# A change to a kernel

A Trainium2 kernel in Tile. Each change is traced through the code before it is run; then its result is given, and at the end why.

## The inputs

From the reference program:

~~~python
D_MODEL = 1024
BATCH = 1
SEQ = 1024
DEPTH = 2
DEC_BATCH = 8
DEC_SEQ = 1
PAST_LEN = 8192
PAGE_SIZE = 128
H_RET = 4
RET_DK = 128
RET_DV = 128
RET_W = H_RET * RET_DV
RET_CHUNK = 128
GM_GROUPS = 4
GM_CH = 128
GM_W = GM_GROUPS * GM_CH
GMLP_CHUNK = 128
MIX_W = RET_W + GM_W
IN_W = 4 * RET_W + 2 * GM_W
D_FF = 2048
CONV_W = 3
ROPE_BASE = 10000.0
EPS = 1e-6
kernel_name = "hybrid_retention_gmlp_convffn_step"
_drawn_inputs = setup_inputs
def setup_inputs(seed: int = 0) -> dict:
    key = jax.random.key(seed)
    ks = jax.random.split(key, 24)
    def nrm(k, shape, s):
        return jax.random.normal(k, shape, jnp.float32) * s
    D = D_MODEL
    return {
        "x_prompt": nrm(ks[0], (BATCH, SEQ, D), 1.0),
        "x_sample": nrm(ks[1], (DEC_BATCH, DEC_SEQ, D), 1.0),
        "state_ret": nrm(ks[2], (DEPTH, DEC_BATCH, H_RET, RET_DK, RET_DV), 0.5),
        "state_conv": nrm(ks[3], (DEPTH, DEC_BATCH, CONV_W - 1, 2 * D_FF), 1.0),
        "c_prompt": nrm(ks[4], (BATCH, D), 1.0),
        "c_sample": nrm(ks[5], (DEC_BATCH, D), 1.0),
        "w_ada": nrm(ks[6], (DEPTH, D, 6 * D), D ** -0.5),
        "b_ada": nrm(ks[7], (DEPTH, 6 * D), 0.01),
        "g_mix": 1.0 + nrm(ks[8], (DEPTH, D), 0.01),
        "w_in": nrm(ks[9], (DEPTH, D, IN_W), D ** -0.5),
        "ret_gn_gain": 1.0 + nrm(ks[10], (DEPTH, RET_W), 0.01),
        "gmlp_ln_gain": 1.0 + nrm(ks[11], (DEPTH, GM_W), 0.01),
        "w_s": nrm(ks[12], (DEPTH, GM_GROUPS, GMLP_CHUNK, GMLP_CHUNK), GMLP_CHUNK ** -0.5),
        "b_s": 1.0 + nrm(ks[13], (DEPTH, GM_GROUPS, GMLP_CHUNK), 0.1),
        "w_out": nrm(ks[14], (DEPTH, MIX_W, D), MIX_W ** -0.5),
        "g_ffn": 1.0 + nrm(ks[15], (DEPTH, D), 0.01),
        "w_up": nrm(ks[16], (DEPTH, D, 2 * D_FF), D ** -0.5),
        "conv_w": nrm(ks[17], (DEPTH, CONV_W, 2 * D_FF), CONV_W ** -0.5),
        "conv_b": nrm(ks[18], (DEPTH, 2 * D_FF), 0.01),
        "w_down": nrm(ks[19], (DEPTH, D_FF, D), D_FF ** -0.5),
        "g_final": 1.0 + nrm(ks[20], (D,), 0.01),
    }
def setup_inputs(seed=0):
    import zlib
    import numpy as np
    out = dict(_drawn_inputs(seed))
    spreads = {}
    factors = {'g_mix': 5.33,
     'ret_gn_gain': 8.0,
     'gmlp_ln_gain': 5.633,
     'g_ffn': 5.493,
     'conv_b': 7.856,
     'g_final': 5.91}
    for name, (base, spread) in spreads.items():
        noise = np.random.default_rng([zlib.crc32(name.encode()), seed]).standard_normal(out[name].shape)
        drawn = base * np.exp(spread * noise) if base else spread * noise
        out[name] = __import__('jax').numpy.asarray(drawn.astype(out[name].dtype))
    for name, factor in factors.items():
        out[name] = (out[name] * factor).astype(out[name].dtype)
    return out
~~~

## The kernel

This version passes the check below. Parts that the changes do not touch are left out, as marked.

~~~python
from contextlib import ExitStack
import concourse.bass as bass
import concourse.tile as tile
from concourse import mybir
from concourse._compat import with_exitstack
F32 = mybir.dt.float32
F32R = mybir.dt.float32r
I32 = mybir.dt.int32
ACTF = mybir.ActivationFunctionType
ALU = mybir.AluOpType
AX = mybir.AxisListType
DEPTH = 2
D = 1024
SEQ = 1024
NB = 8
T = SEQ + NB
CW = 344
NC3 = 3
KT = 8
DFF = 2048
EPS = 1e-6
PAST = 8192
SLOT = T + 2
NSLOT = 22
QW = CW // 4
RS = 64.0 / 9.0
GAMMA = [1.0 - 2.0 ** (-5.0 - h) for h in range(4)]
P_GMIX, P_GFFN, P_GN, P_LN, P_CW, P_CB, P_ADA, P_W00, P_B0, NPAR = 0, 8, 16, 20, 24, 120, 152, 200, 204, 208
OUT_GROUPS = ((0, 1, 4), (5, 2), (3, 6, 7))
DOWN_GROUPS = ((0, 1), (2, 3), (4, 5), (6, 7), (8, 9, 10), (11, 12), (13, 14, 15))
DOWN_AFTER = {2: 0, 4: 1, 6: 2, 8: 3, 11: 4, 15: 5}
GROUPS3 = ((0, 1, 2), (3, 4, 5), (6, 7))
POOL_LO = (0, 2, 3, 5, 6)
ORDER = (2, 0, 1)
RAW = 2
P0 = ()
ADA = (1, 0, 2, 3, 4, 5)
DBG = False
Y1, Y2 = 5.0, 4.0
Y3, Y4, Y5, Y6 = 3.0, 2.0, 4.0, 4.0
KB = 1.31
class Task:
    def __init__(self, gen, after, prio):
        self.gen, self.after, self.prio = gen, after, prio
        self.ready, self.done = 0, False
class Side:
    def __init__(self):
        self.q, self.now = [], 0
    def add(self, gen, after=(), prio=1):
        t = Task(gen, tuple(after), prio)
        i = 0
        while i < len(self.q) and self.q[i].prio <= prio:
            i += 1
        self.q.insert(i, t)
        return t
    def tick(self, us):
        self.now += us
        for t in self.q:
            if t.ready <= self.now and all(a.done for a in t.after):
                try:
                    t.ready = self.now + (next(t.gen) or 1.0)
                except StopIteration:
                    t.done = True
                    self.q.remove(t)
                break
    def drain(self, *tasks):
        if DBG: print("drain at", round(self.now), [(str(t.gen).split()[2], round(t.ready - self.now, 1)) for t in tasks if not t.done])
        while not all(t.done for t in tasks):
            self.tick(0.5)
@with_exitstack
def tile_hybrid_decoder_step(
    ctx: ExitStack, tc: tile.TileContext,
    xT, cT, w_in, w_out, w_up, w_down, w_ada, s_ret, s_conv, wsT, bs, par, gfin,
    rope, cmask, cdec, ident_d, eye8_d,
    yT, acol_o, ncs0_o, rp_o, rs_o, vr_o,
):
    nc = tc.nc
    cp = ctx.enter_context(tc.tile_pool(name="const", bufs=1))
    lp = ctx.enter_context(tc.tile_pool(name="layer", bufs=1))
    tp = ctx.enter_context(tc.tile_pool(name="slots", bufs=NSLOT))
    sp = ctx.enter_context(tc.tile_pool(name="small", bufs=2))
    pb = ctx.enter_context(tc.tile_pool(name="pbig", bufs=2, space=bass.MemoryType.PSUM))
    pq = ctx.enter_context(tc.tile_pool(name="pside", bufs=2, space=bass.MemoryType.PSUM))
    side = Side()
    count = [0]
    def slot(name, dt=F32):
        count[0] += 1
        return tp.tile([128, SLOT], dt, tag="t", name=f"{name}_{count[0]}")
    def big():
        count[0] += 1
        return pb.tile([128, NC3, 512], F32, tag="big", name=f"big_{count[0]}")
    def sps():
        count[0] += 1
        return pq.tile([128, 512], F32, tag="side", name=f"side_{count[0]}")
    def small(shape, name, bufs=2):
        count[0] += 1
        return sp.tile(shape, F32, tag=name, name=f"{name}_{count[0]}", bufs=3 if name == "tok" else bufs)
    def v3(t, off=0):
        return t[:, off:off + T].rearrange("p (c n) -> p c n", c=NC3)
    ident = cp.tile([128, 128], F32, name="ident")
    ones_m = cp.tile([128, 32], F32, name="ones_m")
    eye8 = cp.tile([8, 8], F32, name="eye8")
    qms = [cp.tile([128, 8, 32], F32, name=f"qm{i}") for i in range(1)]
    masks = cp.tile([128, 4, 128], F32, name="masks")
    dec = cp.tile([128, 16], F32, name="dec")
    pars = cp.tile([128, DEPTH, NPAR], F32, name="pars")
    gf = cp.tile([128, 8], F32, name="gf")
    X = cp.tile([128, KT, T], F32, name="X")
    XS = cp.tile([128, KT, NB], F32, name="XS")
    ACS = cp.tile([128, KT, NB], F32, name="ACS")
    Hh = cp.tile([128, KT, T + 2], F32R, name="Hh")
    Hl = cp.tile([128, KT, T + 2], F32R, name="Hl")
    Hhf = Hh.bitcast(F32)
    vrows = cp.tile([128, DEPTH, 4, NB], F32, name="vrows")
    craw = slot("craw")[:, 0:256].rearrange("p (k b) -> p k b", k=KT)
    scond = cp.tile([128, KT, 32], F32, name="scond")
    pieces, units = [], []
    for l in range(DEPTH):
        def add(*aps):
            pieces.extend(aps)
            units.append(len(aps))
        def head(h):
            return [w_in[l, m] for m in (8 + h, 4 + h, h, 12 + h)]
        def group(g):
            return [w_in[l, 20 + g], w_in[l, 16 + g]]
        def rows(w, groups):
            o = 0
            for g in groups:
                yield [w[l, o + i] for i in range(len(g))]
                o += len(g)
        out, down = list(rows(w_out, OUT_GROUPS)), list(rows(w_down, DOWN_GROUPS))
        h0 = head(0)
        add(*h0[0:2])
# ... lines 134 to 140 left out
        for p in range(16):
            if p == 0:
                add(w_up[l, 0], w_up[l, 16])
            else:
                add(w_up[l, p])
                add(w_up[l, 16 + p])
            if p in DOWN_AFTER:
                add(*down[DOWN_AFTER[p]])
        add(*down[-1])
    def split(t, n, eng=nc.vector):
        hi, lo = slot("hi", F32R), slot("lo", F32R)
        nc.scalar.activation(out=hi[:, 0:n], in_=t[:, 0:n], func=ACTF.Copy)
        eng.tensor_tensor(out=lo[:, 0:n], in0=t[:, 0:n], in1=hi.bitcast(F32)[:, 0:n], op=ALU.subtract)
        return hi, lo
    class Weights:
        def __init__(self):
            self.raw, self.split = {}, {}
            self.issued = self.done = self.n = self.unit = 0
        def issue(self, upto):
            while self.issued < min(upto, len(pieces)):
                t = slot("raw")
                nc.sync.dma_start(out=t[:, 0:1024], in_=pieces[self.issued])
                self.raw[self.issued] = t
                self.issued += 1
        def prepare(self):
            i = self.done
            self.issue(i + 1)
            self.split[i] = split(self.raw.pop(i), 1024, nc.gpsimd)
            self.done += 1
            self.issue(self.done + RAW)
        def ahead(self, keep=0):
            if self.unit < len(units) and self.done < self.n + units[self.unit] - keep:
                self.prepare()
        def get(self, lazy=0):
            k = units[self.unit]
            while self.done < self.n + k - lazy:
                self.prepare()
            r = range(self.n, self.n + k)
            self.n += k
            self.unit += 1
            return r
        def __getitem__(self, i):
            while self.done <= i:
                self.prepare()
            return self.split[i]
        def tile(self, unit, t):
            hi, lo = self[unit[t // 8]]
            c = (t % 8) * 128
            return hi[:, c:c + 128], lo[:, c:c + 128]
    W = Weights()
    def mm3(out, whi, wlo, rhi, rlo, start, stop):
        nc.tensor.matmul(out, whi, rhi, start=start, stop=False)
        nc.tensor.matmul(out, whi, rlo, start=False, stop=False)
        nc.tensor.matmul(out, wlo, rhi, start=False, stop=stop)
    def chunk(c, last=0):
        n = CW + (last if c == NC3 - 1 else 0)
        return n, slice(c * CW, c * CW + n)
    def block(ps, whi, wlo, rhi, rlo, start, stop, last=0):
        for w, r, st, sp_ in ((whi, rhi, start, False), (whi, rlo, False, False), (wlo, rhi, False, stop)):
            for c in range(NC3):
                n, s = chunk(c, last)
                nc.tensor.matmul(ps[:, c, 0:n], w, r[:, s], start=st, stop=sp_)
    def unit(evac):
        u = W.get()
        ps = big()
        for k in range(KT):
            hi, lo = W.tile(u, k)
            block(ps, hi, lo, Hh[:, k], Hl[:, k], k == 0, k == KT - 1, 2)
            if k in (2, 4, 6):
                W.ahead()
            if k < KT - 1:
                side.tick(KB)
        evac(ps)
        side.tick(KB)
    def joint(evacs, norms, order, ready):
        u = W.get()
        pss = [big(), big()]
        for o, c in enumerate(order):
            ready(c)
            n, s = chunk(c, 2)
            for i, ps in enumerate(pss):
                for k in range(KT):
                    hi, lo = W.tile(u, i * 8 + k)
                    mm3(ps[:, c, 0:n], hi, lo, Hh[:, k, s], Hl[:, k, s], k == 0, k == KT - 1)
                    side.tick(KB / 3)
            if o == 1:
                W.ahead()
        side.drain(*norms)
        for e, ps in zip(evacs, pss):
            e(ps)
    def partial(acts, gt, first):
        u = W.get(lazy=1)
        K = len(acts)
        for m in range(KT):
            ps = big()
            for k, (ah, al) in enumerate(acts):
                hi, lo = W.tile(u, m * K + k)
                block(ps, hi, lo, ah, al, k == 0, k == K - 1)
                if k < K - 1:
                    side.tick(KB)
            nc.vector.scalar_tensor_tensor(
                out=v3(X[:, m]), in0=ps[:, :, 0:CW], scalar=gt[:, m, 0:1], in1=v3(X[:, m]),
                op0=ALU.mult, op1=ALU.add)
            if first:
                nc.vector.tensor_copy(ACS[:, m], ps[:, 2, CW - NB:CW])
            else:
                nc.vector.tensor_tensor(out=ACS[:, m], in0=ps[:, 2, CW - NB:CW], in1=ACS[:, m], op=ALU.add)
            if m < 2 and W.done < u[-1] + 1:
                W.prepare()
            elif m >= 3:
                W.ahead()
            side.tick(KB)
    def rsqrt(x, y, t):
        tt, stt = nc.vector.tensor_tensor, nc.vector.scalar_tensor_tensor
        nc.vector.tensor_scalar(
            out=y.bitcast(I32), in0=x.bitcast(I32), scalar1=-0.5, scalar2=float(0x5F1FFFF9),
            op0=ALU.mult, op1=ALU.add)
        tt(out=t, in0=y, in1=y, op=ALU.mult)
        stt(out=t, in0=t, scalar=-0.703952253, in1=x, op0=ALU.mult, op1=ALU.mult)
        stt(out=y, in0=t, scalar=0.703952253 * 2.38924456, in1=y, op0=ALU.add, op1=ALU.mult)
        tt(out=t, in0=y, in1=y, op=ALU.mult)
        tt(out=t, in0=t, in1=x, op=ALU.mult)
        stt(out=t, in0=t, scalar=-10.0 / 3.0, in1=t, op0=ALU.add, op1=ALU.mult)
        stt(out=y, in0=t, scalar=5.0, in1=y, op0=ALU.add, op1=ALU.mult)
    def squares(c, ms, hold):
        n = CW if c < 2 else CW - NB
        t = v3(slot("sq"))
        nc.scalar.activation(
            out=t[:, 0:len(ms), 0:n], in_=X[:, ms[0]:ms[-1] + 1, c * CW:c * CW + n], func=ACTF.Square)
        hold.append(t)
        if len(hold) == 2:
            a, b = hold
            nc.gpsimd.tensor_tensor(out=a[:, :, 0:n], in0=a[:, :, 0:n], in1=b[:, :, 0:n], op=ALU.add)
    def inv_rms(c, hold, gate=None, y=None):
        n = CW if c < 2 else CW - NB
        a, _, d = hold
        tt = nc.vector.tensor_tensor
        tt(out=d[:, 0:2, 0:n], in0=a[:, 0:2, 0:n], in1=d[:, 0:2, 0:n], op=ALU.add)
        if c == 2:
            if gate is not None:
                g = small([128, KT, NB], "gs")
                tt(out=g, in0=ACS, in1=gate[:, :, 1:9], op=ALU.mult)
                tt(out=XS, in0=XS, in1=g, op=ALU.add)
            q = small([128, KT, NB], "gs")
            nc.scalar.activation(out=q, in_=XS, func=ACTF.Square)
        tt(out=d[:, 0, 0:n], in0=d[:, 0, 0:n], in1=d[:, 1, 0:n], op=ALU.add)
        if c == 2:
            nc.vector.tensor_reduce(
                out=a[:, 2, n:CW], in_=q.rearrange("p m b -> p b m"), axis=AX.X, op=ALU.add)
        tt(out=a[:, 2, 0:n], in0=d[:, 0, 0:n], in1=a[:, 2, 0:n], op=ALU.add)
        y1, y2 = y or (Y1, Y2)
        yield y1
        ps = sps()
        for j in range(4):
            nc.tensor.matmul(
                ps[32 * j:32 * j + 32, 0:QW], ones_m, a[:, 2, j * QW:(j + 1) * QW], start=True, stop=True,
                tile_position=(0, 32 * j))
        w = small([128, 3, QW], "rw")
        nc.vector.tensor_scalar(
            out=w[:, 0], in0=ps[:, 0:QW], scalar1=EPS * RS, scalar2=None, op0=ALU.add)
        rsqrt(w[:, 0], w[:, 1], w[:, 2])
        yield y2
        r = sps()
        for j in range(4):
            nc.tensor.matmul(
                r[:, j * QW:(j + 1) * QW], ident[:, 32 * j:32 * j + 1].to_broadcast([128, 128]), w[:, 1],
                start=True, stop=True)
        return r
    def columns(B):
        b, t = B[:, :, 0:1].to_broadcast([128, KT, 2]), slice(T, T + 2)
        nc.scalar.activation(out=Hh[:, :, t], in_=b, func=ACTF.Copy)
        nc.vector.tensor_tensor(out=Hl[:, :, t], in0=b, in1=Hhf[:, :, t], op=ALU.subtract)
    def scaled(c, ms, A, late, pool=POOL_LO):
        n = CW if c < 2 else CW - NB
        s = slice(c * CW, c * CW + n)
        t = v3(slot("nt")) if any(m in pool for m in ms) else None
        for j, m in enumerate(ms):
            a, x = A[:, m, 0:1], X[:, m, s]
            if m in pool:
                tm = t[:, j, 0:n]
                nc.scalar.activation(out=tm, in_=x, func=ACTF.Copy, scale=a)
                nc.scalar.activation(out=Hh[:, m, s], in_=tm, func=ACTF.Copy)
                nc.gpsimd.tensor_tensor(out=Hl[:, m, s], in0=tm, in1=Hhf[:, m, s], op=ALU.subtract)
            else:
                nc.scalar.activation(out=Hh[:, m, s], in_=x, func=ACTF.Copy, scale=a)
                late.append(lambda x=x, a=a, m=m: nc.vector.scalar_tensor_tensor(
                    out=Hl[:, m, s], in0=x, scalar=a, in1=Hhf[:, m, s], op0=ALU.mult, op1=ALU.subtract))
    def norm(c, hold, R, A, B, gate=None, y=None):
        n = CW if c < 2 else CW - NB
        r = yield from inv_rms(c, hold, gate, y)
        yield 0.5
        nc.scalar.activation(out=R[:, c * CW:c * CW + n], in_=r[:, 0:n], func=ACTF.Copy)
        if c == 2:
            q = small([128, KT, NB], "gs")
            ss = slice(SEQ, T)
            rb = r[:, CW - NB:CW].unsqueeze(1).to_broadcast([128, KT, NB])
            nc.vector.tensor_tensor(out=q, in0=XS, in1=rb, op=ALU.mult)
            nc.vector.tensor_tensor(out=q, in0=q, in1=A[:, :, 1:9], op=ALU.mult)
            nc.vector.tensor_tensor(out=q, in0=q, in1=B[:, :, 1:9], op=ALU.add)
            nc.scalar.activation(out=Hh[:, :, ss], in_=q, func=ACTF.Copy)
            nc.vector.tensor_tensor(out=Hl[:, :, ss], in0=q, in1=Hhf[:, :, ss], op=ALU.subtract)
    def norm_out(c, hold, g, out, gate=None):
        n = CW if c < 2 else CW - NB
        s = slice(c * CW, c * CW + n)
        r = yield from inv_rms(c, hold, gate)
        yield 1.0
        for ms in GROUPS3:
            t = v3(slot("nt"))
            for j, m in enumerate(ms):
                nc.vector.scalar_tensor_tensor(
                    out=t[:, j, 0:n], in0=X[:, m, s], scalar=g[:, m:m + 1], in1=r[:, 0:n],
                    op0=ALU.mult, op1=ALU.mult)
            nc.sync.dma_start(out=out[:, ms[0]:ms[-1] + 1, s], in_=t[:, 0:len(ms), 0:n])
            if ms[0] == 0 and c == 2:
                q = small([128, KT, NB], "gs")
                rb = r[:, CW - NB:CW].unsqueeze(1).to_broadcast([128, KT, NB])
                nc.vector.tensor_tensor(out=q, in0=XS, in1=rb, op=ALU.mult)
                nc.gpsimd.tensor_tensor(
                    out=q, in0=q, in1=g.unsqueeze(2).to_broadcast([128, KT, NB]), op=ALU.mult)
                nc.sync.dma_start(out=out[:, :, SEQ:T], in_=q)
            yield 1.0
    def rows_scale():
        R = slot("R")
        nc.gpsimd.memset(R[:, SEQ:T], 1.0)
        return R
    def final_partial(acts, gt, A, B=None, out=None):
        u = W.get(lazy=1)
        K = len(acts)
        norms = []
        R = None
        if out is None:
            R = rows_scale()
            columns(B)
        for o, c in enumerate(ORDER):
            n = CW if c < 2 else CW - NB
            s = slice(c * CW, (c + 1) * CW)
            hold, late = [], []
            for ms in GROUPS3:
                ps = big()
                for j, m in enumerate(ms):
                    for k, (ah, al) in enumerate(acts):
                        hi, lo = W.tile(u, m * K + k)
                        mm3(ps[:, j, 0:CW], hi, lo, ah[:, s], al[:, s], k == 0, k == K - 1)
                    if j < len(ms) - 1:
                        side.tick(K * KB / 3)
                for j, m in enumerate(ms):
                    xs = X[:, m, c * CW:c * CW + n]
                    nc.vector.scalar_tensor_tensor(
                        out=xs, in0=ps[:, j, 0:n], scalar=gt[:, m, 0:1], in1=xs, op0=ALU.mult, op1=ALU.add)
                if c == 2:
                    sl = slice(ms[0], ms[-1] + 1)
                    nc.vector.tensor_tensor(
                        out=ACS[:, sl], in0=ps[:, 0:len(ms), n:CW], in1=ACS[:, sl], op=ALU.add)
                while late:
                    late.pop(0)()
                if out is None:
                    scaled(c, ms, A, late)
                squares(c, ms, hold)
                if o == 0 and ms[0] == 0:
                    W[u[-1]]
                if o >= 1 and out is None:
                    W.ahead()
                side.tick(K * KB / 3)
            while late:
                late.pop(0)()
            gate = gt if c == 2 else None
            norms.append(side.add(
                norm(c, hold, R, A, B, gate) if out is None else norm_out(c, hold, A, out, gate),
                after=norms[-1:], prio=0))
        return R, norms
    class Ada:
        def __init__(self, l, mod):
            self.l, self.mod, self.raw, self.i = l, mod, {}, 0
        def issue(self, upto):
            while self.i < min(upto, 48):
                t = slot("ada")
                nc.sync.dma_start(out=t[:, 0:1024], in_=w_ada[self.l, ADA[self.i // 8], self.i % 8])
                self.raw[self.i] = t
                self.i += 1
        def part(self, p, ahead):
            mod = self.mod
            ps = sps()
            for k in range(KT):
                i = ADA.index(p) * 8 + k
                self.issue(min(i + ahead, i - k + 8))
                w = self.raw.pop(i)
                for j in range(4):
                    nc.tensor.matmul(
                        ps[32 * j:32 * j + 32, 0:256], scond[:, k, :], w[:, j * 256:(j + 1) * 256],
                        start=(k == 0), stop=(k == KT - 1), tile_position=(0, 32 * j))
                yield
            t = small([128, 256], "adat", 1)
            nc.scalar.activation(out=t, in_=ps[:, 0:256], func=ACTF.Copy)
            yield 2
            ps = sps()
            for n in range(2):
                nc.tensor.transpose(ps[:, n * 128:(n + 1) * 128], t[:, n * 128:(n + 1) * 128], ident)
            src = ps[:, 0:256].rearrange("p (n j b) -> p j n b", n=2, j=4)[:, :, :, 0:9]
            bias = pars[:, self.l, P_ADA + p * 8:P_ADA + (p + 1) * 8].rearrange("p (j n) -> p j n", n=2)
            nc.vector.tensor_tensor(
                out=mod[:, p].rearrange("p (j n) b -> p j n b", n=2), in0=src,
                in1=bias.unsqueeze(3).to_broadcast([128, 4, 2, 9]), op=ALU.add)
            if p in (0, 3):
                sh = mod[:, p]
                nc.vector.tensor_tensor(
                    out=sh[:, :, 1:9], in0=sh[:, :, 1:9], in1=sh[:, :, 0:1].to_broadcast([128, 8, 8]),
                    op=ALU.subtract)
            if p in (1, 4):
                g0 = P_GMIX if p == 1 else P_GFFN
                gb = pars[:, self.l, g0:g0 + 8].unsqueeze(2).to_broadcast([128, 8, 9])
                nc.vector.scalar_tensor_tensor(
                    out=mod[:, p], in0=mod[:, p], scalar=1.0, in1=gb, op0=ALU.add, op1=ALU.mult)
    mods = [cp.tile([128, 6, 8, 9], F32, name=f"mod{l}") for l in range(DEPTH)]
    adas = [Ada(l, mods[l]) for l in range(DEPTH)]
    def col(l, c):
        return pars[:, l, c:c + 1]
    def rows_out(ps, R, name):
        a, b = slot(name), small([128, 1], "wb", 4)
        nc.scalar.activation(out=b, in_=ps[:, 2, CW:CW + 1], func=ACTF.Copy)
        nc.vector.tensor_tensor(out=v3(a), in0=ps[:, :, 0:CW], in1=v3(R), op=ALU.mult)
        return a, b
    def halves(src, dst, evac):
        for hf in range(2):
            ps = sps()
            for q in range(4):
                t0 = (hf * 4 + q) * 128
                nc.tensor.transpose(ps[:, q * 128:(q + 1) * 128], src[:, t0:t0 + 128], ident)
            evac(hf, ps)
            yield
    def row_norm(rows, n, nch, qd=None):
        st = small([128, 8, 6], "st")
        mv = small([128, 8, 2], "mv")
        f, x, t = [small([128, 8], nm)[0:n, 0:nch] for nm in ("fac", "facx", "fact")]
        for q in range(nch):
            nc.vector.bn_stats(out=st[0:n, q], in_=rows[0:n, q * 128:(q + 1) * 128])
        if nch > 1:
            yield 2.0
        for q in range(nch):
            nc.vector.bn_aggr(out=mv[0:n, q], in_=st[0:n, q])
        nc.vector.tensor_scalar(
            out=x, in0=mv[0:n, 0:nch, 1], scalar1=RS if qd is None else qd[0], scalar2=EPS * RS,
            op0=ALU.mult, op1=ALU.add)
        rsqrt(x, f, t)
        if qd is not None:
            nc.vector.tensor_scalar(out=f, in0=f, scalar1=qd[1], scalar2=None, op0=ALU.mult)
        if nch > 1:
            yield 2.5
        for q in range(nch):
            r = rows[0:n, q * 128:(q + 1) * 128]
            nc.vector.tensor_scalar(
                out=r, in0=r, scalar1=mv[0:n, q, 0:1], scalar2=f[:, q:q + 1], op0=ALU.subtract, op1=ALU.mult)
    class Head:
        def __init__(self, l, h, R, cos, sin):
            self.l, self.h, self.R, self.cos, self.sin = l, h, R, cos, sin
            self.tasks = []
        def rope_evac(self, ps, name):
            q, b = rows_out(ps, self.R, name)
            sw = slot(name + "s")
            nc.scalar.activation(out=q[:, 0:T], in_=q[:, 0:T], func=ACTF.Identity, bias=b)
            nc.scalar.activation(out=sw[0:64, 0:T], in_=q[64:128, 0:T], func=ACTF.Copy)
            nc.scalar.activation(out=sw[64:128, 0:T], in_=q[0:64, 0:T], func=ACTF.Copy)
            self.sw = sw
            return q
        def rope(self, q, sw):
            nc.vector.tensor_tensor(out=q[:, 0:T], in0=q[:, 0:T], in1=self.cos[:, 0:T], op=ALU.mult)
            nc.vector.tensor_tensor(out=sw[:, 0:T], in0=sw[:, 0:T], in1=self.sin[:, 0:T], op=ALU.mult)
            nc.vector.tensor_tensor(out=q[:, 0:T], in0=q[:, 0:T], in1=sw[:, 0:T], op=ALU.add)
        def evac_v(self, ps):
            self.v, b = rows_out(ps, self.R, "v")
            nc.scalar.activation(out=self.v[:, 0:T], in_=self.v[:, 0:T], func=ACTF.Identity, bias=b)
            self.tasks.append(side.add(self.task_v()))
        def evac_k(self, ps):
            self.k = self.rope_evac(ps, "k")
            self.tasks.append(side.add(self.task_k(self.sw), after=self.tasks))
        def evac_q(self, ps):
            self.q = self.rope_evac(ps, "q")
            self.tasks.append(side.add(self.task_q(self.sw), after=self.tasks))
        def evac_g(self, ps):
            self.g, b = rows_out(ps, self.R, "g")
            nc.scalar.activation(out=self.g[:, 0:T], in_=self.g[:, 0:T], func=ACTF.Silu, bias=b)
            self.tasks.append(side.add(self.task_o(), after=self.tasks))
        def evacs(self):
            return [self.evac_v, self.evac_k, self.evac_q, self.evac_g]
        def task_v(self):
            self.vt = slot("vt")
            yield 1.5
            def ev(hf, ps):
                nc.scalar.activation(out=self.vt[:, hf * 512:(hf + 1) * 512], in_=ps, func=ACTF.Copy)
            yield from halves(self.v, self.vt, ev)
            ps = sps()
            nc.tensor.transpose(ps[0:8, 0:128], self.v[:, SEQ:T], ident)
            self.vbd = slot("vbd")
            nc.vector.tensor_tensor(
                out=self.vbd[0:8, 0:1024].rearrange("p (b e) -> p b e", b=8),
                in0=ps[0:8, 0:128].unsqueeze(1).to_broadcast([8, 8, 128]),
                in1=eye8.unsqueeze(2).to_broadcast([8, 8, 128]), op=ALU.mult)
            self.S0 = slot("S0")
            nc.gpsimd.dma_start(
                out=self.S0[:, 0:1024].rearrange("p (b e) -> p b e", b=8), in_=s_ret[self.l, self.h])
        def task_k(self, sw):
            h = self.h
            yield Y5
            self.rope(self.k, sw)
            kt = slot("kt")
            yield Y6
            def ev(hf, ps):
                nc.scalar.activation(
                    out=kt[:, hf * 512:(hf + 1) * 512], in_=ps, func=ACTF.Identity, scale=dec[:, h:h + 1])
            yield from halves(self.k, kt, ev)
            ps = sps()
            nc.tensor.transpose(ps[0:8, 0:128], self.k[:, SEQ:T], ident)
            ks = small([8, 128], "tok")
            nc.scalar.activation(out=ks, in_=ps[0:8, 0:128], func=ACTF.Copy, scale=128.0 ** -0.5)
            yield
            self.S = slot("S")
            S = self.S[:, 0:1024].rearrange("p (c e) -> p c e", c=8)
            for hf in range(2):
                ps = sps()
                for q in range(4):
                    t = slice((hf * 4 + q) * 128, (hf * 4 + q + 1) * 128)
                    nc.tensor.matmul(ps[:, q * 128:(q + 1) * 128], kt[:, t], self.vt[:, t], start=True, stop=True)
                for q in range(4):
                    c = hf * 4 + q
                    kv = ps[:, q * 128:(q + 1) * 128]
                    if c == 0:
                        nc.vector.tensor_copy(S[:, 0], kv)
                    else:
                        nc.vector.scalar_tensor_tensor(
                            out=S[:, c], in0=S[:, c - 1], scalar=GAMMA[h] ** 128, in1=kv, op0=ALU.mult, op1=ALU.add)
                yield
            nc.gpsimd.dma_start(out=rp_o[self.l, h], in_=S[:, 7])
            for hf in range(2):
                ps = sps()
                s = slice(hf * 512, (hf + 1) * 512)
                nc.tensor.matmul(ps, ks, self.vbd[0:8, s], start=True, stop=True)
                nc.vector.scalar_tensor_tensor(
                    out=self.S0[:, s], in0=self.S0[:, s], scalar=GAMMA[h], in1=ps, op0=ALU.mult, op1=ALU.add)
                yield
            nc.gpsimd.dma_start(
                out=rs_o[self.l, h], in_=self.S0[:, 0:1024].rearrange("p (b e) -> p b e", b=8))
        def task_q(self, sw):
# ... lines 582 to 586 left out
            nc.vector.tensor_copy(qm.rearrange("p b n -> p (b n)")[:, 0:232:33], self.q[:, SEQ:T])
            at = slot("at")
            for hf in range(2):
                ps = sps()
                for q in range(4):
                    t = slice((hf * 4 + q) * 128, (hf * 4 + q + 1) * 128)
                    nc.tensor.matmul(ps[:, q * 128:(q + 1) * 128], self.k[:, t], self.q[:, t], start=True, stop=True)
                nc.vector.tensor_tensor(
                    out=at[:, hf * 512:(hf + 1) * 512].rearrange("p (c i) -> p c i", c=4),
                    in0=ps.rearrange("p (c i) -> p c i", c=4),
                    in1=masks[:, h].unsqueeze(1).to_broadcast([128, 4, 128]), op=ALU.mult)
                yield
            ps = sps()
            for b in range(8):
                j = b // 2
                nc.tensor.matmul(
                    ps[32 * j:32 * j + 32, 0:128], qm[:, b], self.S0[:, b * 128:(b + 1) * 128],
                    start=(b % 2 == 0), stop=(b % 2 == 1), tile_position=(0, 32 * j))
            self.os = small([128, 128], "os")
            nc.scalar.activation(out=self.os, in_=ps[:, 0:128], func=ACTF.Copy)
            yield 1.5
            self.o = slot("o")
            for hf in range(2):
                ps = sps()
                for q in range(4):
                    c = hf * 4 + q
                    t = slice(c * 128, (c + 1) * 128)
                    out = ps[:, q * 128:(q + 1) * 128]
                    nc.tensor.matmul(out, at[:, t], self.vt[:, t], start=True, stop=(c == 0))
                    if c:
                        nc.tensor.matmul(
                            out, self.q[:, t], self.S[:, (c - 1) * 128:c * 128], start=False, stop=True)
                nc.scalar.activation(out=self.o[:, hf * 512:(hf + 1) * 512], in_=ps, func=ACTF.Copy)
                yield
            yield from row_norm(self.os, 128, 1)
            yield 1.0
            yield from row_norm(self.o, 128, 8, (dec[:, 8 + h:9 + h], dec[:, 4 + h:5 + h]))
            yield 2.5
        def task_o(self):
            l, h = self.l, self.h
            mix = slot("mix")
            gain = col(l, P_GN + h)
            yield 2
            def ev(hf, ps):
                s = slice(hf * 512, (hf + 1) * 512)
                nc.vector.scalar_tensor_tensor(
                    out=mix[:, s], in0=ps, scalar=gain, in1=self.g[:, s], op0=ALU.mult, op1=ALU.mult)
            yield from halves(self.o, mix, ev)
            ps = sps()
            nc.tensor.transpose(ps[:, 0:128], self.os, ident)
            for j in range(4):
                nc.vector.scalar_tensor_tensor(
                    out=mix[:, SEQ + 2 * j:SEQ + 2 * j + 2], in0=ps[:, 34 * j:34 * j + 2], scalar=gain,
                    in1=self.g[:, SEQ + 2 * j:SEQ + 2 * j + 2], op0=ALU.mult, op1=ALU.mult)
            self.mix = split(mix, T)
    class Group:
        def __init__(self, l, g, R, wst, bsb):
            self.l, self.g, self.R, self.wst, self.bsb = l, g, R, wst, bsb
            self.tasks = []
        def evac_vv(self, ps):
            self.vv, b = rows_out(ps, self.R, "vv")
            nc.scalar.activation(out=self.vv[:, 0:T], in_=self.vv[:, 0:T], func=ACTF.Gelu_apprx_tanh, bias=b)
            self.tasks.append(side.add(self.task_v()))
        def evac_u(self, ps):
            self.u, b = rows_out(ps, self.R, "u")
            nc.scalar.activation(out=self.u[:, 0:T], in_=self.u[:, 0:T], func=ACTF.Gelu_apprx_tanh, bias=b)
            self.tasks.append(side.add(self.task_s(), after=self.tasks))
        def evacs(self):
            return [self.evac_vv, self.evac_u]
        def task_v(self):
            l, g = self.l, self.g
            self.vn = slot("vn")
            yield 2.5
            def ev(hf, ps):
                nc.scalar.activation(out=self.vn[:, hf * 512:(hf + 1) * 512], in_=ps, func=ACTF.Copy)
            yield from halves(self.vv, self.vn, ev)
            ps = sps()
            nc.tensor.transpose(ps[0:8, 0:128], self.vv[:, SEQ:T], ident)
            vr = small([8, 128], "tok")
            nc.scalar.activation(out=vr, in_=ps[0:8, 0:128], func=ACTF.Copy)
            yield
            yield from row_norm(self.vn, 128, 8)
            yield 1.5
            yield from row_norm(vr, 8, 1)
            yield 3.0
            ps = sps()
            nc.tensor.transpose(ps[:, 0:8], vr, ident[0:8, 0:8])
            self.ss = small([128, 8], "ss")
            vo = vrows[:, l, g]
            nc.vector.tensor_scalar(out=vo, in0=ps[:, 0:8], scalar1=col(l, P_LN + g), scalar2=None, op0=ALU.mult)
            nc.vector.tensor_scalar(
                out=self.ss, in0=vo, scalar1=col(l, P_W00 + g), scalar2=col(l, P_B0 + g),
# ... lines 679 to 699 left out
        def __init__(self, l, R, cbs, acol):
            self.l, self.R, self.cbs, self.acol = l, R, cbs, acol
            self.f, self.tasks = {}, {}
        def get(self, *ps):
            side.drain(*[self.tasks[p] for p in ps])
            return [tuple(t[:, 0:T] for t in self.f.pop(p)) for p in ps]
        def conv(self, ps, i):
            l = self.l
            w = [col(l, P_CW + 32 * t + i) for t in range(3)]
            c = slot("c")
            nc.gpsimd.memset(c[:, T:SLOT], 0.0)
            a, b = rows_out(ps, self.R, "a")
            nc.scalar.activation(out=a[:, 0:T], in_=a[:, 0:T], func=ACTF.Identity, bias=b)
            nc.scalar.activation(
                out=c[:, 0:T], in_=a[:, 0:T], func=ACTF.Identity, scale=w[2], bias=col(l, P_CB + i))
            nc.scalar.activation(out=self.acol[:, i], in_=a[:, SEQ - 2:T], func=ACTF.Copy)
            return a, c
        def taps(self, ac, i):
            a, c = ac
            w = [col(self.l, P_CW + 32 * t + i) for t in range(3)]
            for off, wt in ((1, w[1]), (2, w[0])):
                nc.vector.scalar_tensor_tensor(
                    out=c[:, off:off + T], in0=a[:, 0:T], scalar=wt, in1=c[:, off:off + T],
                    op0=ALU.mult, op1=ALU.add)
            nc.vector.scalar_tensor_tensor(
                out=c[:, SEQ:T], in0=a[:, SEQ:T], scalar=w[2], in1=self.cbs[:, i], op0=ALU.mult, op1=ALU.add)
            return c
        def evac_a(self, ps, p):
            ac = self.conv(ps, p)
            def rest():
                yield Y3
                self.c1 = self.taps(ac, p)
                nc.scalar.activation(out=self.c1[:, 0:T], in_=self.c1[:, 0:T], func=ACTF.Silu)
            self.first = side.add(rest())
        def evac_b(self, ps, p):
            ac = self.conv(ps, 16 + p)
            def rest():
                yield Y3
                c1, c2 = self.c1, self.taps(ac, 16 + p)
                yield Y4
                nc.vector.tensor_tensor(out=c2[:, 0:T], in0=c2[:, 0:T], in1=c1[:, 0:T], op=ALU.mult)
                hi, lo = slot("ahi", F32R), slot("alo", F32R)
                nc.scalar.activation(out=hi[:, 0:T], in_=c2[:, 0:T], func=ACTF.Copy)
                yield 2
                nc.vector.tensor_tensor(
                    out=lo[:, 0:T], in0=c2[:, 0:T], in1=hi.bitcast(F32)[:, 0:T], op=ALU.subtract)
                self.f[p] = (hi, lo)
            self.tasks[p] = side.add(rest(), after=[self.first])
        def evacs(self, p):
            return [lambda ps: self.evac_a(ps, p), lambda ps: self.evac_b(ps, p)]
    with tc.manual_schedule():
# ... lines 751 to 761 left out
        nc.scalar.activation(out=scond, in_=craw, func=ACTF.Silu)
        def load_x(c, ms=slice(0, KT)):
            s = slice(c * CW, (c + 1) * CW)
            nc.sync.dma_start(out=X[:, ms, s], in_=xT[:, ms, s])
        A, B = mods[0][:, 1], mods[0][:, 0]
        adas[0].issue(8)
        W.issue(1)
        for ms in GROUPS3:
# ... lines 770 to 776 left out
        R = rows_scale()
        norms, holds = [], [[], [], []]
# ... lines 779 to 792 left out
        def start(c):
            if c == 2:
                t0 = adas[0].part(0, 8)
                for g, n in ((t0, 3), (ns[0], 1), (t0, 6), (ns[0], 1), (t0, 1), (ns[0], 2)):
                    for _ in range(n):
                        next(g, None)
                columns(B)
                norms.extend(side.add(g, prio=0) for g in ns[1:])
        for l in range(DEPTH):
# ... lines 802 to 806 left out
            wst = lp.tile([128, 4, 128], F32, tag="la", name=f"wst{l}")
            bsb = lp.tile([128, 4, 128], F32, tag="lb", name=f"bsb{l}")
# ... lines 809 to 812 left out
            def run_units(ev):
                for e in ev:
                    unit(e)
            def mixes(ks):
                objs = [(heads + grps)[k] for k in ks]
                side.drain(*[o.tasks[-1] for o in objs])
                return [tuple(t[:, 0:T] for t in o.mix) for o in objs]
# ... lines 820 to 850 left out
            cbs = lp.tile([128, 32, 8], F32, tag="la", name=f"cbs{l}")
            acol = lp.tile([128, 32, 10], F32, tag="lb", name=f"acol{l}")
            def bc(c0):
                return pars[:, l, c0:c0 + 32].unsqueeze(2).to_broadcast([128, 32, 8])
# ... lines 855 to 881 left out
def kernel(**inputs):
# ... lines 883 to 889 left out
    L = DEPTH
    def feat(x):
        return np.moveaxis(x.reshape(x.shape[:-1] + (-1, 128)), -1, -2)
# ... lines 893 to 896 left out
    def cols(w):
        m = w.shape[2] // 128
        return w.reshape(L, 8, 128, m, 128).transpose(0, 3, 2, 1, 4).reshape(L, m, 128, 1024)
    def rows(w, groups):
        t = w.reshape(L, -1, 128, 8, 128)
        o = np.concatenate([t[:, list(g)].transpose(0, 3, 1, 2, 4).reshape(L, -1, 128, 128) for g in groups], 1)
        return o.reshape(L, -1, 8, 128, 128).transpose(0, 1, 3, 2, 4).reshape(L, -1, 128, 1024)
# ... lines 904 to 939 left out
    for name, v in ins.items():
        v = np.ascontiguousarray(v)
        arrays[f"in_{name}"] = v
        args.append(nc.dram_tensor(f"in_{name}", v.shape, _mybir.dt.from_np(v.dtype), kind="ExternalInput").ap())
    for name, shape in outs.items():
        args.append(nc.dram_tensor(f"out_{name}", shape, F32, kind="ExternalOutput").ap())
# ... lines 946 to 962 left out
~~~

## The check

Each version is built for the chip and then run in the instruction-level simulator with its race detector on. The run must end, and the outputs must be finite and agree with the reference within bounds. A version can fail by a data race, a semaphore race, a deadlock, NaN or inf, wrong values, a read of memory that it has not written, or a refusal by the build. The simulator fills memory that was never written with NaN and refuses most reads of bytes that still belong to an earlier tile. Tile gives a tile its slot at its first write; tiles of one tag take their slots in the order in which the code first writes them, while other ready work may be reordered; a deadlock over slots is found when the kernel is built.

## Change 1, to the kernel above

~~~diff
--- before.py
+++ after.py
@@ -313,18 +313,16 @@
     def scaled(c, ms, A, late, pool=POOL_LO):
         n = CW if c < 2 else CW - NB
         s = slice(c * CW, c * CW + n)
-        t = v3(slot("nt")) if any(m in pool for m in ms) else None
         for j, m in enumerate(ms):
             a, x = A[:, m, 0:1], X[:, m, s]
+            nc.scalar.activation(out=Hh[:, m, s], in_=x, func=ACTF.Copy, scale=a)
+            def lo(eng, x=x, a=a, m=m):
+                eng.scalar_tensor_tensor(
+                    out=Hl[:, m, s], in0=x, scalar=a, in1=Hhf[:, m, s], op0=ALU.mult, op1=ALU.subtract)
             if m in pool:
-                tm = t[:, j, 0:n]
-                nc.scalar.activation(out=tm, in_=x, func=ACTF.Copy, scale=a)
-                nc.scalar.activation(out=Hh[:, m, s], in_=tm, func=ACTF.Copy)
-                nc.gpsimd.tensor_tensor(out=Hl[:, m, s], in0=tm, in1=Hhf[:, m, s], op=ALU.subtract)
+                lo(nc.gpsimd)
             else:
-                nc.scalar.activation(out=Hh[:, m, s], in_=x, func=ACTF.Copy, scale=a)
-                late.append(lambda x=x, a=a, m=m: nc.vector.scalar_tensor_tensor(
-                    out=Hl[:, m, s], in0=x, scalar=a, in1=Hhf[:, m, s], op0=ALU.mult, op1=ALU.subtract))
+                late.append(lambda lo=lo: lo(nc.vector))
     def norm(c, hold, R, A, B, gate=None, y=None):
         n = CW if c < 2 else CW - NB
         r = yield from inv_rms(c, hold, gate, y)
~~~

### Trace

**Step 1. The diff, one hunk in `scaled`.**
- The line `t = v3(slot("nt")) if ...` is removed: one fewer allocation from pool `tp`, tag "t" (22 slots), per call.
- `nc.scalar.activation(out=Hh[:, m, s], in_=x, func=ACTF.Copy, scale=a)` now runs for every m. It reads `X` and `A`, and writes `Hh` (F32R).
- New closure `lo(eng)`: a `scalar_tensor_tensor` that writes `Hl[:, m, s]` (F32R) and reads `x`, pointer scalar `a` and `Hhf[:, m, s]`.
- For m in `pool`, `lo(nc.gpsimd)` replaces two ScalarE copies through `tm` and one `nc.gpsimd.tensor_tensor`.
- For other m, `late.append(lambda lo=lo: lo(nc.vector))` replaces the old lambda.
- No PSUM bank and no explicit semaphore is touched.

**Step 2. The loop by hand.** `ORDER = (2, 0, 1)`, `POOL_LO = (0, 2, 3, 5, 6)`.
- c=2: n = 344 − 8 = 336, s = 688:1024. c=0: s = 0:344. c=1: s = 344:688.
- ms=(0,1,2): m=0 and 2 go to GpSimd, m=1 goes to `late`.
- ms=(3,4,5): m=3 and 5 to GpSimd, m=4 to `late`.
- ms=(6,7): m=6 to GpSimd, m=7 to `late`.

`final_partial` calls `scaled(c, ms, A, late)` with the default `pool` whenever `out is None`. That gives 5 GpSimd `scalar_tensor_tensor` per chunk and 15 per such call. `norm(c, hold, R, A, B, gate)` is queued under the same condition, and the FFN units need `R` and `Hh`, so the new instruction is traced. The start-up call of `scaled` lies in lines left out, and its `pool` argument is not known.

**Step 3. Does the closure bind the right values?** `x`, `a` and `m` are default arguments of `lo`, and `lo` is a default argument of the lambda, so each deferred call keeps its own m. `s` is a free variable of `scaled`, assigned once per call, so a lambda popped during the next group still sees its own chunk. `while late: late.pop(0)()` runs before each `scaled` and after the ms loop, so m=7 is flushed before `norm` is queued. The binding holds.

**Step 4. Who writes each operand before it is read?** `Hhf[:, m, s]` is `Hh.bitcast(F32)`, written by the activation one line above with the same m and s. `x` is written by `scalar_tensor_tensor(out=xs, ...)` over `X[:, m, c * CW:c * CW + n]`, the same range, earlier in that ms trip. `A[:, m, 0:1]` is part of `mod`, which the activation already read at this place. Columns 1024:1032 of `Hh`/`Hl` come from `norm`, and 1032:1034 from `columns`; both are unchanged. Every (m, s) of `Hl` still has exactly one writer: five m on GpSimd and three on VectorE.

**Step 5. Ordering.** GpSimd now reads `X` and `A` directly. The next writer of `X[:, m, s]` is the `scalar_tensor_tensor` in a later `partial` or `final_partial`. All are pool tiles, so Tile records the read-after-write edge from ScalarE and the write-after-read edge to VectorE from their access history. The edges removed were those through `tm`: ScalarE to ScalarE, ScalarE to GpSimd, and the slot release. None guarded another buffer, since `Hl` and `Hh` keep their own edges against earlier matmul readers. On the GpSimd queue the neighbours are the `lo` of another m and `tensor_tensor(out=a[:, :, 0:n], ...)` in `squares`; these share no written bytes with the new instruction. No race follows.

**Step 6. Slots.** Nine "nt" tiles per `final_partial` call with `out is None` disappear from tag "t". Could that create a slot deadlock? The remaining tiles are first written in the same order, and each finds at most as many live tiles ahead of it as before. Pressure on the 22 slots falls, and SBUF use is unchanged, since the pool size is fixed by `NSLOT`.

**Step 7. Values.** Before, `tm` = fl(a·x), hi = `tm` rounded to F32R, and lo = `tm` − hi. After, hi = F32R(a·x) and lo = fl(x·a) − hi. In both forms hi + lo equals fl(a·x) up to the rounding of lo into F32R, because the subtraction uses the `Hhf` that was actually stored. If the instruction ran, the results would differ only at rounding level, with no source of NaN.

**Step 8. Is the new operand set legal for GpSimd's memory access?** `X`, `mods`, `Hh` and `Hl` all come from `cp`, an SBUF pool, so the ban on PSUM for GpSimd is met. All operands start at partition 0 with 128 partitions and 4-byte elements at element-aligned offsets. The F32R output is the same tile and slice that the removed GpSimd `tensor_tensor` wrote. Memory and shape are in order.

**Step 9. Is the instruction itself available on GpSimd?** This is the one new pairing of opcode and engine. The printed kernel uses GpSimd for `tensor_tensor`, `memset` and `dma_start` only. Every printed `scalar_tensor_tensor` is on `nc.vector`, including those in `taps` with purely SBUF operands. The removed branch paid a slot and an extra ScalarE pass per m to form `tm`, so that GpSimd needed only a two-tensor subtract. The `else` branch beside it used the fused form on VectorE, so the detour is specific to the engine.

The Trainium skill, "VectorE: DVE Perf Modes", lists `scalar_tensor_tensor` among the Vector instructions whose inputs the compiler back end checks. The Trainium skill, "GPSIMD Engine Reference", describes Pool instructions as opcodes looked up in a resident table of Q7 kernels, with two read FIFOs. The operations it names include `tensor_tensor`, `tensor_reduce`, `iota`, `memset`, `tensor_copy`, DMAs and collective triggers. The new call needs two tensor streams, a per-partition pointer scalar and two chained ALU operations. The Trainium skill does not say outright whether Pool has that opcode, so this point is not proven either way. The detour may also have been chosen for speed. The evidence on hand leans towards an instruction that the engine check of the build rejects on Pool, and no printed line closes the suspicion.

**Step 10. Weighing.** Steps 3 to 8 close: binding, first writes, ordering, slots, values and memory spaces give no failure. One suspicion stays open, `lo(nc.gpsimd)`, which issues a `scalar_tensor_tensor` with a pointer scalar on GpSimd. It is traced in every `final_partial` with `out is None`, whatever the schedule, so a rejection would come at build time, before any simulation. Should the build accept the opcode, the version would pass, the riskiest access being GpSimd's read of `Hhf[:, m, s]`, closed by the activation directly above it. The forecast is a refusal by the build, with a pass as the only real alternative.

Verdict before the run: the build refuses it (chance of passing: 30 in 100).

### Result

The version was refused by the build.

~~~text
ValueError: I-4312: Engine Pool is invalid for TensorScalarPtr instruction. Must be DVE. A scalar_tensor_tensor runs only on the Vector engine (DVE), and the compiler refuses the program. Use nc.vector.scalar_tensor_tensor
  line 857, in tile_hybrid_decoder_step: R, norms = final_partial(a, gt1, mod[:, 4], mod[:, 3])
  line 395, in final_partial: scaled(c, ms, A, late)
  line 323, in scaled: lo(nc.gpsimd)
  line 320, in lo: eng.scalar_tensor_tensor(
~~~

## Trying a fix

Step 9 suspected this pairing. I-4312 names Pool on TensorScalarPtr: line 320, `eng.scalar_tensor_tensor(`, reached through line 323, `lo(nc.gpsimd)`. The repair must issue that call on VectorE. A GpSimd product stored in F32R `Hl` would lose the residual, and an F32 temporary would restore the removed slot.

~~~diff
--- before.py
+++ after.py
@@ -321,5 +321,5 @@
                     out=Hl[:, m, s], in0=x, scalar=a, in1=Hhf[:, m, s], op0=ALU.mult, op1=ALU.subtract)
             if m in pool:
-                lo(nc.gpsimd)
+                lo(nc.vector)
             else:
                 late.append(lambda lo=lo: lo(nc.vector))
~~~

The five pool indices then use the same instruction on VectorE as m = 1, 4 and 7, still without `tm` or its slot. They run at once, so a left-out start-up caller need not flush more of `late`. Each reads `Hhf` just written by ScalarE, an edge that Tile tracks, and only VectorE's queue grows. The main remaining risk is a second fault that the refusal hid, such as a changed order meeting a slot limit; fewer live slots make that unlikely. Chance of passing: 95 in 100.

The patched version passed the check.

The run confirms the cure for the check: with all eight `lo` calls of a chunk on VectorE, the patched version passed, though it was not run on a chip. It still does without the "nt" slot and keeps the single ScalarE pass per m, but gives up GpSimd's share of `Hl`. `pool` now decides only whether `lo` is issued at once or through `late`. The remark on a start-up caller guesses at left-out lines.

## Why change 1 failed

The deciding rule is the build's: `scalar_tensor_tensor` runs only on VectorE, wherever its operands lie. Before the change, ScalarE formed `tm` = a·x in a separate F32 tile, and GpSimd ran only a `tensor_tensor` subtract, which the build accepts there. The fused form was kept for the m outside `pool`, on `nc.vector`.

On a chip. The build refuses this version, so no program exists and nothing reaches a chip.

The trace in hindsight. Step 9 decided it, by isolating `scalar_tensor_tensor` on GpSimd as the new pairing. It rested on inference from the `tm` detour and called the point "not proven either way"; the message settled it. Step 5's list of neighbours on the GpSimd queue is incomplete: it omits the `tensor_tensor` that `split` issues for `W.prepare` and the `memset` in `rows_scale`, neither of which writes bytes that `lo` touches. Step 2 left the start-up call of `scaled` open because its lines are left out; the traceback passes through `final_partial`, so, if the build reports the first offending instruction, no earlier call put `lo` on GpSimd.

The pass of the patched version agrees with steps 3, 6 and 7 on binding, slots and values, since it keeps the closure, the missing "nt" tiles and the fused arithmetic. Step 5's ordering was not run with GpSimd as the engine of `lo`. The patched version showed no second fault.

To carry over. When a change passes the engine as a parameter or moves a fused instruction from `nc.vector` to `nc.gpsimd`, check that the instruction exists on the new engine: by the build's message, `scalar_tensor_tensor` runs only on VectorE, even with all operands in SBUF.
